# A change to a kernel

A Trainium2 kernel in Tile. Each change is traced through the code before it is run; then its result is given, and at the end why.

## The inputs

From the reference program:

~~~python
D_MODEL = 1024
BATCH = 1
SEQ = 256
DEPTH = 1
SSM_GROUP = 16
SSM_STATE = 64
SSM_WIDTH = D_MODEL // 2
SSM_GROUPS = SSM_WIDTH // SSM_GROUP
HEAD_DIM = 64
N_HEADS = D_MODEL // HEAD_DIM
N_KV = N_HEADS // 4
HPG = N_HEADS // N_KV
ATTN_WIDTH = N_HEADS * HEAD_DIM
KV_WIDTH = N_KV * HEAD_DIM
CMP_BLOCK = 32
CMP_STRIDE = 16
CMP_HIDDEN = 4 * HEAD_DIM
SLC_BLOCK = 64
SLC_TOPK = 16
WINDOW = 512
Q_CHUNK = 64
FORCED_SCORE = 1e4
IN_WIDTH = ATTN_WIDTH + 6 * KV_WIDTH + 3 * N_HEADS + SSM_WIDTH + 2 * D_MODEL
N_GROUPS = 4
EXP_PER_GROUP = 8
N_EXPERTS = N_GROUPS * EXP_PER_GROUP
TOPK_IN_GROUP = 2
D_EXPERT = D_MODEL // 4
MOE_BLOCK = 128
EPS = 1e-6
NEG = -1e30
GRID_W = 64
CTX_LEN = 256
NA_HEADS = 8
NA_WIN_R = 8
NA_WIN_C = 16
GQA_HEADS = 8
GQA_KV_HEADS = 2
Q_BLOCK = 128
ROPE_THETA = 10000.0
N_EXPERTS_2 = 32
TOP_K = 4
D_FF = D_MODEL
SWIGLU_LIMIT = 7.0
SWIGLU_ALPHA = 1.702
EXPERT_BLOCK = 128
NORM_EPS = 1e-6
NA_WIDTH = NA_HEADS * HEAD_DIM
IN_COLS = sum(IN_SPLITS)
def setup_inputs(seed=0):
    out = dict(first_inputs(seed))
    for name, value in second_inputs(seed + 1).items():
        if name != "x":
            out[name + "_2"] = value
    return out
def setup_inputs(seed=0):
    import zlib
    import numpy as np
    out = dict(_drawn_inputs(seed))
    spreads = {}
    factors = {'ada_b': 2.86,
     'norm1_g': 8.0,
     'ssm_lam_re': 8.0,
     'ssm_lam_im': 3.211,
     'ssm_log_dt': 3.302,
     'ssm_b_re': 4.525,
     'ssm_b_im': 6.224,
     'ssm_c_re': 5.281,
     'ssm_c_im': 4.282,
     'nsa_cmp_pos': 8.0,
     'norm2_g': 2.701,
     'moe_b_group': 8.0,
     'moe_b_expert': 7.041,
     'g_pre_mix_2': 2.766,
     'g_post_ffn_2': 4.008,
     'rpb_2': 4.691,
     'g_qnorm_2': 4.212,
     'g_knorm_2': 6.384,
     'b_router_2': 3.074,
     'b_gu_2': 8.0,
     'b_dn_2': 8.0}
    for name, (base, spread) in spreads.items():
        noise = np.random.default_rng([zlib.crc32(name.encode()), seed]).standard_normal(out[name].shape)
        drawn = base * np.exp(spread * noise) if base else spread * noise
        out[name] = __import__('jax').numpy.asarray(drawn.astype(out[name].dtype))
    for name, factor in factors.items():
        out[name] = (out[name] * factor).astype(out[name].dtype)
    return out
~~~

## The kernel

This version passes the check below. Parts that the changes do not touch are left out, as marked.

~~~python
import math
from collections import deque
from contextlib import ExitStack
import numpy as np
import concourse.bass as bass
import concourse.bacc as bacc
import concourse.tile as tile
from concourse import mybir
from concourse.bass import ds
from concourse.bass_utils import run_bass_kernel_spmd
F32 = mybir.dt.float32
I32 = mybir.dt.int32
U32 = mybir.dt.uint32
AF = mybir.ActivationFunctionType
ALU = mybir.AluOpType
AX = mybir.AxisListType
PSUM = bass.MemoryType.PSUM
P = 128
D = 1024
T = 256
NEG = -1e30
NR1 = 3
NR2 = 3
MAGIC = 1.5 * 2.0 ** 23
def shape_constants():
# ... lines 26 to 31 left out
    parts["iota"] = np.tile(np.arange(T), (P, 1))
# ... lines 33 to 54 left out
def bcast(ap, shape):
    return ap.to_broadcast(shape)
def backwards(ap):
    dims = [list(x) for x in ap.ap]
    step, n = dims[-1]
    return bass.AP(tensor=ap.tensor, offset=ap.offset + step * (n - 1), ap=dims[:-1] + [[-step, n]])
class Ring:
    def __init__(self, eng, pieces):
        self.eng = eng
        self.pieces = pieces
        self.index = {key: i for i, (key, _) in enumerate(pieces)}
        self.tiles = {}
        self.free = deque()
        self.limit = {}
        self.loaded = 0
        self.used = 0
    def add(self, pool, n, until=None):
        self.limit[id(pool)] = len(self.pieces) if until is None else self.index[until]
        self.free.extend([pool] * n)
        self._load()
    def _load(self):
        while self.loaded < len(self.pieces):
            self.free = deque(x for x in self.free if self.limit[id(x)] > self.loaded)
            if not self.free:
                break
            pool = self.free.popleft()
            key, loads = self.pieces[self.loaded]
            w = pool.tile([P, 4096], F32, tag="w", name=f"w{self.loaded}")
            for dst, src in loads(w):
                self.eng.dma_start(dst, src)
            self.tiles[key] = (w, pool)
            self.loaded += 1
    def get(self, key):
        return self.tiles[key][0]
    def done(self, n=1):
        for _ in range(n):
            self.free.append(self.tiles[self.pieces[self.used][0]][1])
            self.used += 1
        self._load()
def body(tc, a, off, stop=None, dump=None):
    nc = tc.nc
    with ExitStack() as es:
        _body(tc, nc, a, off, es, stop, dump)
def _body(tc, nc, a, off, es, stop, dump):
    V, S, G, PE = nc.vector, nc.scalar, nc.gpsimd, nc.tensor
    cst = es.enter_context(tc.tile_pool(name="cst", bufs=1, reuse_waits="tile"))
    psum = es.enter_context(tc.tile_pool(name="psum", bufs=1, space=PSUM))
    sm = es.enter_context(tc.tile_pool(name="sm", bufs=4, reuse_waits="tile"))
    def ps(tag, bufs, name=None):
        return psum.tile([P, 512], F32, tag=tag, bufs=bufs, name=name or tag)
    def mmps():
        return ps("mm", 3)
    def trps():
        return ps("tr", 2)
    C = cst.tile([P, sum(v[1] for v in off.values())], F32, name="C")
    def k(key):
        o, n = off[key]
        return C[:, o:o + n]
    def cols(w, c0, n):
        return w.rearrange("(p c) f -> p c f", p=P)[:, :, c0:c0 + n]
    def whole(src_of):
        return src_of
    def piece_cols(w, c0, n):
        return lambda t: [(t[:, :8 * n].rearrange("p (c f) -> p c f", c=8), cols(w, c0, n))]
# ... lines 119 to 122 left out
    def half(tag, v, h):
        pieces.append(((tag, v, h), piece_cols(ada if tag == "ada" else wmod, v * 1024 + h * 512, 512)))
    def win(key, c0, n=512):
        pieces.append((key, piece_cols(w_in, c0, n)))
# ... lines 127 to 149 left out
    def load_nwo(t, j):
        r = t.rearrange("p (g i f) -> p g i f", g=2, i=4)
        return [(r[64 * s:64 * s + 64, gp], nwo[s, :, gp, :, 512 * j:512 * j + 512]) for s in range(2) for gp in range(2)]
# ... lines 153 to 159 left out
    def load_gu1(t, e):
        r = t.rearrange("p (j c f) -> p j c f", j=2, c=8)
        return [(r[:, j], moe1[j][e].rearrange("(p c) f -> p c f", p=P)) for j in range(2)]
    def load_dn1(t, e):
        r = t.rearrange("p (j c f) -> p j c f", j=2, c=2)
        return [(r[:, j], moe1[2][e + j].rearrange("(p c) f -> p c f", p=P)) for j in range(2)]
# ... lines 166 to 197 left out
    ring = Ring(nc.sync, pieces)
    ringp = es.enter_context(tc.tile_pool(name="ring", bufs=5, reuse_waits="tile"))
    x1 = cst.tile([P, 2, D], F32, name="x1")
    sta = es.enter_context(ExitStack())
    pa = sta.enter_context(tc.tile_pool(name="pa", bufs=1, reuse_waits="tile"))
    hcp = es.enter_context(ExitStack())
    phc = hcp.enter_context(tc.tile_pool(name="phc", bufs=1, side="right"))
    hcT = phc.tile([P, 8, T], F32, tag="hc", name="hcT")
    scn = es.enter_context(ExitStack())
    psn = scn.enter_context(tc.tile_pool(name="psn", bufs=1, side="right", reuse_waits="tile"))
    stp = es.enter_context(ExitStack())
    pp = stp.enter_context(tc.tile_pool(name="pp", bufs=1, side="right", reuse_waits="tile"))
    ident = k("ident")
    Q = nc.sync
    def vec_pc(name, src):
        t = cst.tile([P, 8], F32, name="v_" + name)
        Q.dma_start(t, src.rearrange("(p c) -> p c", p=P))
        return t
    lam = pp.tile([16, 2, P], F32, name="lam")
    ldt = pp.tile([16, 2], F32, name="ldt")
    braw = pp.tile([P, 2, 16, 16], F32, name="braw")
    craw = pp.tile([P, 2, 4, 64], F32, name="craw")
    dcol = psn.tile([P, 4], F32, name="dcol")
    cx = pp.tile([P, 2, D], F32, name="cx")
    posr = psn.tile([32, P], F32, name="posr")
    w2 = psn.tile([P, 2, 2, 64], F32, name="w2")
    gkb = cst.tile([P, 64], F32, name="gkb")
    gqb = cst.tile([P, 64], F32, name="gqb")
    ab = cst.tile([P, 6, 8], F32, name="ab")
    bm = cst.tile([P, 6, 8], F32, name="bm_")
# ... lines 228 to 249 left out
    def const_col(v, name):
        t = cst.tile([P, 1], F32, name=name)
        V.memset(t, v)
        return t
# ... lines 254 to 257 left out
    sh3 = cst.tile([P, 8, 2], F32, name="sh3")
    sc3 = cst.tile([P, 8, 2], F32, name="sc3")
    sh4 = cst.tile([P, 8, 1], F32, name="sh4")
    gc = cst.tile([P, 4, 8, 1], F32, name="gc")
    sh2 = cst.tile([P, 8, 1], F32, name="sh2")
    sc2 = cst.tile([P, 8, 1], F32, name="sc2")
    A2 = cst.tile([P, 8], F32, name="A2")
    sc4 = cst.tile([P, 8, 1], F32, name="sc4")
    A4 = cst.tile([P, 8], F32, name="A4")
    iota = k("iota")
    def router_weights(ws, bs, name):
        F = sum(w.shape[1] for w in ws)
        w = cst.tile([P, 8, F], F32, name="rw" + name)
        b = cst.tile([P, F], F32, name="rb" + name)
        o = 0
        for wp, bp in zip(ws, bs):
            f = wp.shape[1]
            Q.dma_start(w[:, :, o:o + f], wp.rearrange("(p c) f -> p c f", p=P))
            Q.dma_start(b[:, o:o + f], bass.AP(tensor=bp.tensor, offset=bp.offset, ap=[[0, P], [1, f]]))
            o += f
        return w, b
    def fold_router(w, b, A, sh):
        F = w.shape[2]
        pt = mmps()
        for c in range(8):
            PE.matmul(pt[:, :F], bcast(sh[:, c], [P, P]), w[:, c, :], start=(c == 0), stop=(c == 7))
        V.tensor_tensor(b, b, pt[:, :F], op=ALU.add)
        G.tensor_tensor(w, w, bcast(A[:, :, None], [P, 8, F]), op=ALU.mult)
# ... lines 286 to 293 left out
    def silu_into(dst, src, n):
        th = sm.tile([P, 8], F32, name="th")
        S.activation(th, src, AF.Tanh, scale=0.5)
        h = sm.tile([P, 8], F32, name="hx")
        V.tensor_scalar(h, src, 0.5, None, op0=ALU.mult)
        V.scalar_tensor_tensor(dst, bcast(th[:, :, None], [P, 8, n]), 1.0, bcast(h[:, :, None], [P, 8, n]),
                               op0=ALU.add, op1=ALU.mult)
    def in_order():
        return tc.manual_schedule(engines={mybir.EngineType.PE, mybir.EngineType.Activation, mybir.EngineType.DVE})
    ordered = es.enter_context(ExitStack())
    ordered.enter_context(in_order())
    cs = cst.tile([P, 8, 32], F32, name="cs")
    silu_into(cs, ctile, 32)
    cs2 = cst.tile([P, 8, 32], F32, name="cs2")
    silu_into(cs2[:, :, 0:16], c2t, 16)
    silu_into(cs2[:, :, 16:32], cct, 16)
    def mod_rows(key, lhs, pool=None):
        w = ring.get(key).rearrange("p (c f) -> p c f", c=8)
        pt = mmps()
        for c in range(8):
            j = c % 4
            PE.matmul(pt[32 * j:32 * j + 32, :], lhs[:, c, :], w[:, c, :], start=(c < 4), stop=(c >= 4), tile_position=(0, 32 * j))
        ring.done()
        rows = (pool or sm).tile([P, 512], F32, tag="modrows", bufs=2 if pool else 1, name="rows")
        S.copy(rows, pt)
        return rows
    def pick(pt, h, rows, sel=None):
        sel = k("ecol") if sel is None else sel
        n = sel.shape[1]
        rv = rows.rearrange("q (p c) -> q c p", c=8)
        for c in range(8):
            PE.matmul(pt[64 * h:64 * h + 64, n * c:n * c + n], rv[:, c, :], sel, start=True, stop=True, tile_position=(0, 64 * h))
    def add_bias(dst, pt, bias):
        n = dst.shape[2]
        V.tensor_tensor(dst, pt[:, :8 * n].rearrange("p (c n) -> p c n", c=8), bcast(bias[:, :, None], [dst.shape[0], 8, n]), op=ALU.add)
    def mod_half(tag, v, h, dst, bias, sel=None):
        r = slice(64 * h, 64 * h + 64)
        pt = trps()
        pick(pt, h, mod_rows((tag, v, h), cs if tag == "ada" else cs2), sel)
        add_bias(dst[r], pt[r], bias[r])
    def mod_pc(tag, v, dst, bias, sel=None):
        for h in range(2):
            mod_half(tag, v, h, dst, bias, sel)
    def expand(cols, dst):
        dv = dst.rearrange("q (p c) -> q c p", c=8)
        for h in range(2):
            pt = mmps()
            for c in range(4):
                PE.matmul(pt[:, P * c:P * c + P], bcast(cols[:, 4 * h + c:4 * h + c + 1], [P, P]), ident, start=True, stop=True)
            S.copy(dv[:, 4 * h:4 * h + 4], pt.rearrange("q (c p) -> q c p", c=4))
    def rstd_of(src, n, name, keep=None):
        pool = keep or sm
        tag = name if keep else ""
        r2 = pool.tile([P, n], F32, tag=f"rt{n}" + tag, name="rt" + name)
        for i in range(n):
            rstd_row(src[:, i], r2[:, i:i + 1], name + str(i))
        return r2
    def rstd_row(src, dst, name):
        ss = sm.tile([P, 2], F32, tag="ss", name="ss" + name)
        for h in range(2):
            S.activation(ps("o", 1), src[:, 512 * h:512 * h + 512], AF.Square, accum_out=ss[:, h:h + 1])
        V.tensor_tensor(ss[:, 0:1], ss[:, 0:1], ss[:, 1:2], op=ALU.add)
        V.tensor_scalar(ss[:, 0:1], ss[:, 0:1], 1.0 / D, 1e-6, op0=ALU.mult, op1=ALU.add)
        G.tensor_tensor(dst, ss[:, 0:1], mhalf, op=ALU.pow)
# ... lines 358 to 371 left out
    ctab = [psn.tile([P, 4, T], F32, tag=f"ct{b}", name=f"ct{b}") for b in range(4)]
    stab = [psn.tile([P, 4, T], F32, tag=f"st{b}", name=f"st{b}") for b in range(4)]
    par = psn.tile([P, 4, 16], F32, name="par")
    BT = psn.tile([P, 4, 2, P], F32, name="BT")
    CT = psn.tile([P, 2, 16, 32], F32, name="CT")
    hT = pa.tile([P, 8, T], F32, name="hT")
    def exact_exp(dst, src, shape, tag):
        def tl(nm, dt=F32):
            return pp.tile(shape, dt, name=f"{tag}_{nm}")
# ... lines 381 to 396 left out
    def sincos(sin_dst, cos_dst, turns, tmp):
        V.tensor_scalar(tmp, turns, MAGIC, -MAGIC, op0=ALU.add, op1=ALU.add)
        V.tensor_tensor(turns, turns, tmp, op=ALU.subtract)
        tp = float(np.float32(2 * math.pi) * np.float32(1 - 2.0 ** -23))
        S.activation(sin_dst, turns, AF.Sin, scale=tp)
        V.scalar_tensor_tensor(tmp, turns, -1.0, turns, op0=ALU.mult, op1=ALU.max)
        S.activation(cos_dst, tmp, AF.Sin, scale=-tp, bias=halfpi[:tmp.shape[0]])
    dt = pp.tile([16, 2], F32, name="dt")
    exact_exp(dt, ldt, [16, 2], "e1")
    prm = pp.tile([16, 4, P], F32, name="prm")
    tmp = pp.tile([16, 8, P], F32, tag="prt", name="prt")
    dtb = bcast(dt[:, :, None], [16, 2, 64])
    def v2(x):
        return x.rearrange("i (s q) -> i s q", s=2)
# ... lines 411 to 437 left out
    def tables(b):
        tn = pp.tile([P, 4, T], F32, tag="tn", bufs=2, name="tn")
        t2 = pp.tile([P, 4, T], F32, tag="t2", bufs=1, name="t2")
        G.tensor_tensor(tn, bcast(k("iota")[:, None, :], [P, 4, T]), bcast(par[:, 1, 4 * b:4 * b + 4, None], [P, 4, T]), op=ALU.mult)
        sincos(stab[b], ctab[b], tn, t2)
    def scan_weights():
        bd = pp.tile([P, 2, 16, 32], F32, tag="prt", name="bd")
        G.memset(bd, 0.0)
        bt = pp.tile([P, 4, 16, 16], F32, tag="t2", bufs=1, name="bt")
        def crb(j):
            return bcast(par[:, 2 + j, :, None], [P, 16, 16])
# ... lines 449 to 469 left out
    sh1 = cst.tile([P, 8, 1], F32, name="sh1")
    sc1 = cst.tile([P, 8, 1], F32, name="sc1")
# ... lines 472 to 488 left out
    A1 = cst.tile([P, 8], F32, name="A1")
# ... lines 490 to 492 left out
    def proj_T(w, c0, pt, o=0, x=None, n=8):
        x = hT if x is None else x
        for c in range(n):
            PE.matmul(pt[:, o:o + T], w[:, c, c0:c0 + 128], x[:, c, :], start=(c == 0), stop=(c == n - 1))
    def proj(w, c0, ncol, pt, n_t, x=None):
        x = hT if x is None else x
        for c in range(8):
            PE.matmul(pt[:, :ncol], x[:, c, 128 * n_t:128 * n_t + 128], w[:, c, c0:c0 + ncol], start=(c == 0), stop=(c == 7))
    def wv(key, c=8):
        w = ring.get(key)
        return w.rearrange("p (c f) -> p c f", c=c)
    tables(0)
    uT = psn.tile([P, 4, T], F32, name="uT")
# ... lines 506 to 521 left out
    pb = sta.enter_context(tc.tile_pool(name="pb", bufs=1, reuse_waits="tile"))
    pw = scn.enter_context(tc.tile_pool(name="pw", bufs=2, side="right", reuse_waits="tile"))
    yT = pa.tile([P, 4, T], F32, name="yT")
    def gelu(dst, src, shape):
        sq = pw.tile([P, 2, T], F32, tag="rot2", bufs=1, name="gsq")[:, 0, :]
        S.activation(sq, src, AF.Square)
        V.tensor_scalar(sq, sq, 0.044715, 1.0, op0=ALU.mult, op1=ALU.add)
        V.tensor_tensor(sq, sq, src, op=ALU.mult)
        S.activation(sq, sq, AF.Tanh, scale=math.sqrt(2.0 / math.pi))
        V.tensor_scalar(sq, sq, 0.5, 0.5, op0=ALU.mult, op1=ALU.add)
        V.tensor_tensor(dst, sq, src, op=ALU.mult)
    def scan_block(b):
        py = ps("o", 1)
        for i4 in range(4):
# ... lines 536 to 543 left out
            t1 = pw.tile([P, 2, T], F32, tag="rot1", bufs=3, name="rot1")
            t2 = pw.tile([P, 2, T], F32, tag="rot2", bufs=1, name="rot2")
# ... lines 546 to 549 left out
            z = pw.tile([P, 2, T], F32, tag="z", name="z")
# ... lines 551 to 553 left out
            s = pw.tile([P, 2, T], F32, tag="rot1", bufs=3, name="s")
# ... lines 555 to 560 left out
        yb = pw.tile([P, T], F32, tag="yb", bufs=1, name="yb")
# ... lines 562 to 578 left out
    def project_q(gp):
        w = wv(("q", gp))
        for i2 in range(2):
            pt = mmps()
            for ii in range(2):
                i = 2 * i2 + ii
                for c in range(8):
                    for s in range(2):
                        PE.matmul(pt[64 * s:64 * s + 64, T * ii:T * ii + T], w[:, c, 256 * s + 64 * i:256 * s + 64 * i + 64], hT[:, c, :],
                                  start=(c == 0), stop=(c == 7), tile_position=(0, 64 * s))
            S.copy(qT[:, 4 * gp + 2 * i2:4 * gp + 2 * i2 + 2, :], pt.rearrange("p (b t) -> p b t", b=2))
        ring.done()
    kz = pb.tile([P, 2, 4, T], F32, name="kz")
    vt = pb.tile([P, 2, 2, T], F32, name="vt")
    kcz = pb.tile([P, 4, 32], F32, name="kcz")
    vcz = pb.tile([P, 4, 4, 64], F32, name="vcz")
    qT = pb.tile([P, 8, T], F32, tag="qT", name="qT")
    gts = pb.tile([P, 2, 48], F32, name="gts")
    G.memset(kz, 0.0)
    G.memset(kcz, 0.0)
    pcp = scn.enter_context(tc.tile_pool(name="pcp", bufs=1, side="right", reuse_waits="tile"))
    pt = trps()
    PE.transpose(pt[:, :32], posr, ident[:32, :32])
    posT = pcp.tile([P, 32], F32, name="posT")
# ... lines 603 to 613 left out
    kx = psn.tile([P, 2, 4, P], F32, tag="ct0", name="kx")
    msc = psn.tile([P, D], F32, tag="st0", name="msc")
# ... lines 616 to 629 left out
    for j in range(4):
        lks.append(pcp.tile([P, 4, 16], F32, name=f"lk{j}"))
# ... lines 632 to 680 left out
    pt_ = att.enter_context(tc.tile_pool(name="patt", bufs=1, side="right", reuse_waits="tile"))
# ... lines 682 to 684 left out
    pcm = pt_.tile([P, 2, 16, 32], F32, name="pcm")
    cneg = pt_.tile([P, 2, 32], F32, name="cneg")
    cmp01 = k("cmp01").rearrange("p (n f) -> p n f", n=2)
    V.tensor_scalar(cneg, cmp01, -NEG, NEG, op0=ALU.mult, op1=ALU.add)
    for n in range(2):
# ... lines 690 to 699 left out
        mx = sm.tile([P, 16], F32, tag="cmx", bufs=2, name="cmx")
# ... lines 701 to 703 left out
        su = sm.tile([P, 16], F32, tag="csu", bufs=2, name="csu")
# ... lines 705 to 709 left out
    pcT = pt_.tile([P, 4, T], F32, name="pcT")
# ... lines 711 to 717 left out
    attnT = pt_.tile([P, 8, T], F32, name="attnT")
    for blk in range(8):
        gp, i = divmod(blk, 4)
        po = ps("o", 1)
        for s in range(2):
# ... lines 723 to 725 left out
            for br in range(2):
# ... lines 727 to 729 left out
                e = pw.tile([P, 384], F32, tag="att_e", bufs=3, name="e")
                mx = sm.tile([P, 2], F32, tag="mx", bufs=4, name="mx")
# ... lines 732 to 734 left out
                su = sm.tile([P, 2], F32, tag="su", bufs=4, name="su")
# ... lines 736 to 745 left out
                eT = pw.tile([P, 384], F32, tag="att_t", bufs=3, name="eT")
                S.copy(eT, pt2[:, :384])
                PE.matmul(out, vt[:, 0, br, 64 * g:64 * g + 64], eT[:, :T], start=(br == 0), stop=False, tile_position=(0, 64 * s))
                PE.matmul(out[:, P:], vt[:, 1, br, 64 * g:64 * g + 64], eT[:, T:], start=False, stop=False, tile_position=(0, 64 * s))
            PE.matmul(out, vcz[:, g, i, :], pcT[:, g, :], start=False, stop=True, tile_position=(0, 64 * s))
        V.tensor_copy(attnT[:, blk, :], po[:, :T])
    if stop == "att":
        nc.sync.dma_start(dump["attnT"], attnT); return
    g1b = sta.enter_context(tc.tile_pool(name="pg1", bufs=1, reuse_waits="tile")).tile([P, D], F32, name="g1b")
    expand(gc[:, 0, :, 0], g1b)
    pm = sta.enter_context(tc.tile_pool(name="pm", bufs=1, reuse_waits="tile"))
    sg = pm.tile([P, 16, T], F32, name="sg")
    for j in range(4):
        if j < 2:
            mod_half("ada", 4, j, sc2, ab[:, 4])
        else:
            mod_half("ada", 5, j - 2, gc[:, 1], ab[:, 5])
        w = wv(("mg", j))
        for b2 in range(2):
# ... lines 765 to 769 left out
            V.tensor_scalar(sg[:, m:m + 2, :], sg[:, m:m + 2, :], 0.5, 0.5, op0=ALU.mult, op1=ALU.add)
        ring.done()
    mod_half("wmod", 0, 0, sh3, bm[:, 0], k("esel"))
    V.scalar_tensor_tensor(A2, sc2[:, :, 0], 1.0, g2n, op0=ALU.add, op1=ALU.mult)
    fold_router(wA1, cb1, A2, sh2)
    ssmT = pm.tile([P, 4, T], F32, name="ssmT")
    w = wv("glu", 8)
    for b2 in range(2):
# ... lines 778 to 780 left out
        th = pt_.tile([P, 2, T], F32, tag="gth", bufs=1, name="gth")
        S.activation(th, pt.rearrange("p (b t) -> p b t", b=2), AF.Tanh, scale=0.5)
        V.tensor_scalar(th, th, 0.5, 0.5, op0=ALU.mult, op1=ALU.add)
        V.tensor_tensor(ssmT[:, 2 * b2:2 * b2 + 2, :], th, yT[:, 2 * b2:2 * b2 + 2, :], op=ALU.mult)
    ring.done()
    mT = pb.tile([P, 8, T], F32, tag="qT", name="mT")
    w = wv("swo", 4)
    for b2 in range(4):
# ... lines 789 to 792 left out
        V.tensor_tensor(mT[:, m:m + 2, :], pt.rearrange("p (b t) -> p b t", b=2), sg[:, 8 + m:10 + m, :], op=ALU.mult)
    ring.done()
    mod_half("wmod", 0, 1, sh3, bm[:, 0], k("esel"))
    for j in range(2):
        w = wv(("nwo", j))
        for b2 in range(2):
# ... lines 799 to 803 left out
            G.tensor_tensor(mT[:, m:m + 2, :], mT[:, m:m + 2, :], sg[:, m:m + 2, :], op=ALU.add)
        ring.done()
        mod_half("wmod", 1, j, sc3, bm[:, 1], k("esel"))
    V.scalar_tensor_tensor(sc3, sc3, 1.0, bcast(gpre[:, :, None], [P, 8, 2]), op0=ALU.add, op1=ALU.mult)
# ... lines 808 to 810 left out
    for n in range(2):
        for j in range(2):
# ... lines 813 to 816 left out
            tm = pt_.tile([P, 512], F32, tag="ytmp", bufs=2, name="ytmp")
            V.tensor_tensor(tm, pt, g1b[:, o], op=ALU.mult)
            V.tensor_tensor(x1[:, n, o], x1[:, n, o], tm, op=ALU.add)
    ring.done(2)
    att.close()
    sta.close()
# ... lines 823 to 825 left out
    ringq = rq.enter_context(tc.tile_pool(name="ringq", bufs=NR1, reuse_waits="tile"))
    ring.add(ringq, NR1, "ka")
    m1 = es.enter_context(ExitStack())
    p1 = m1.enter_context(tc.tile_pool(name="p1", bufs=1, reuse_waits="tile"))
    r1 = es.enter_context(ExitStack())
    pr = r1.enter_context(tc.tile_pool(name="pr", bufs=1, reuse_waits="tile"))
    rstd2 = p1.tile([P, 2], F32, name="rstd2")
    W1 = p1.tile([P, 2, 32], F32, name="W1")
    posm1 = p1.tile([P, 2, 32], F32, name="posm1")
    cnt1 = p1.tile([P, 32], F32, name="cnt1")
    def rs(shape, name, dt=F32):
        return pr.tile(shape, dt, name=name)
    def logits(n, x, rstd, wA, cb, dst):
        F = wA.shape[2]
        xv = x[:, n].rearrange("t (p c) -> t c p", c=8)
        xr = pr.tile([P, 8, P], F32, tag="xr", bufs=2, name="xr")
        for h in range(2):
            pt = trps()
            for c in range(4):
                PE.transpose(pt[:, P * c:P * c + P], xv[:, 4 * h + c, :], ident)
            (S.copy if h else V.tensor_copy)(xr[:, 4 * h:4 * h + 4, :], pt.rearrange("p (c t) -> p c t", c=4))
        rstd_row(x[:, n], rstd[:, n:n + 1], f"l{n}")
        pt = mmps()
# ... lines 849 to 851 left out
    def slots_of(M, posm, cnt):
        pt = trps()
        PE.matmul(pt[:, 0:32], k("before"), M[:, 0], start=True, stop=True)
        PE.matmul(pt[:, 32:64], k("ones"), M[:, 0], start=True, stop=False)
        PE.matmul(pt[:, 32:64], k("before"), M[:, 1], start=False, stop=True)
        PE.matmul(pt[:, 64:96], k("ones"), M[:, 0], start=True, stop=False)
        PE.matmul(pt[:, 64:96], k("ones"), M[:, 1], start=False, stop=True)
        V.scalar_tensor_tensor(posm, pt[:, :64].rearrange("p (n f) -> p n f", n=2), 1.0, M, op0=ALU.add, op1=ALU.mult)
        V.tensor_scalar(posm, posm, -1.0, None, op0=ALU.add)
        V.tensor_copy(cnt, pt[:, 64:96])
    M1 = rs([P, 2, 32], "M1")
    lg = rs([P, 2, 40], "lg")
    for n in range(2):
# ... lines 865 to 875 left out
        V.tensor_copy(f8, i8)
        V.tensor_scalar(goh, iota[:, 0:4], f8[:, 0:1], None, op0=ALU.is_equal)
        V.tensor_scalar(goh, goh, -NEG, NEG, op0=ALU.mult, op1=ALU.add)
        ev = rs([P, 4, 8], f"ev{n}")
# ... lines 880 to 887 left out
        oh = rs([P, 2, 32], f"oh{n}")
        V.tensor_tensor(oh, bcast(iota[:, None, 0:32], [P, 2, 32]), bcast(f8b[:, 0:2, None], [P, 2, 32]), op=ALU.is_equal)
        V.tensor_tensor(M1[:, n], oh[:, 0], oh[:, 1], op=ALU.add)
        V.tensor_scalar(sc[:, 0:1], t8[:, 0:1], -1.0, None, op0=ALU.mult)
# ... lines 892 to 900 left out
    nx1 = p1.tile([1, 8], I32, name="nx1")
    qm = rs([1, 8], "qm")
    V.tensor_reduce(qm, cnt1[0:1, :].rearrange("p (q e) -> p q e", e=4), axis=AX.X, op=ALU.max)
    V.tensor_scalar(qm, qm, 1.0, -1.0, op0=ALU.max, op1=ALU.add)
    V.tensor_copy(nx1, qm)
    V.tensor_scalar(nx1, nx1, 5, None, op0=ALU.arith_shift_right)
    big1 = p1.tile([1, 1], I32, name="big1")
    V.tensor_reduce(big1, nx1, axis=AX.X, op=ALU.max)
    if stop == "r1":
        for nm, t in (("W1", W1), ("posm1", posm1), ("cnt1", cnt1)):
            nc.sync.dma_start(dump[nm], t)
        nc.sync.dma_start(dump["nx1"], nx1)
        return
    r1.close()
    w1s = es.enter_context(ExitStack())
    acc = p1.tile([P, 2, D], F32, name="acc")
    pw1 = w1s.enter_context(tc.tile_pool(name="pw1", bufs=1, reuse_waits="tile"))
    xv1 = x1.rearrange("t n (p c) -> t n c p", c=8)
    def all_tokens(pool, rstd, A, sh):
        hT = pool.tile([P, 8, T], F32, name="hTf")
        for n in range(2):
            xn = pool.tile([P, D], F32, tag="xnf", name="xnf")
# ... lines 923 to 933 left out
    def gather1(q, slots, tag):
        Sm = pw1.tile([P, 2, 4, 32], F32, tag="Sm", name="Sm")
        Sw = pw1.tile([P, 2, 4, 32], F32, tag="Sw", name="Sw")
        e4 = slice(4 * q, 4 * q + 4)
        for n in range(2):
            V.tensor_tensor(Sm[:, n], bcast(posm1[:, n, e4, None], [P, 4, 32]), bcast(slots[:, None, :], [P, 4, 32]), op=ALU.is_equal)
            V.tensor_tensor(Sw[:, n], Sm[:, n], bcast(W1[:, n, e4, None], [P, 4, 32]), op=ALU.mult)
            V.tensor_scalar(Sm[:, n], Sm[:, n], rstd2[:, n:n + 1], None, op0=ALU.mult)
        xT = pw1.tile([P, 8, P], F32, tag="xT" + tag, bufs=1 if tag else 2, name="xT")
        for c2 in range(2):
            pt = ps("sc", 2)
            for cc in range(4):
                c = 4 * c2 + cc
                for n in range(2):
                    PE.matmul(pt[:, P * cc:P * cc + P], xv1[:, n, c, :], Sm[:, n].rearrange("p e s -> p (e s)"),
                              start=(n == 0), stop=(n == 1))
            for cc in range(4):
                c = 4 * c2 + cc
                if cc % 2:
                    S.activation(xT[:, c], pt[:, P * cc:P * cc + P], AF.Identity, scale=A2[:, c:c + 1], bias=sh2[:, c])
                else:
                    V.tensor_scalar(xT[:, c], pt[:, P * cc:P * cc + P], A2[:, c:c + 1], sh2[:, c], op0=ALU.mult, op1=ALU.add)
        pt = trps()
        for n in range(2):
            PE.transpose(pt[:, P * n:P * n + P], Sw[:, n].rearrange("p e s -> p (e s)"), ident)
        sT = pw1.tile([P, 2, P], F32, tag="sT" + tag, bufs=1 if tag else 2, name="sT")
        S.copy(sT, pt[:, :T].rearrange("p (c s) -> p c s", c=2))
        return xT, sT
    def up1(q, xT, tag):
        pg = mmps()
        for c in range(8):
            for j in range(4):
                w = ring.get(("gu1", 4 * q + j)).rearrange("p (j c f) -> p c j f", j=2, c=8)
                PE.matmul(pg[32 * j:32 * j + 32, :].rearrange("p (j f) -> p j f", j=2), xT[:, c, 32 * j:32 * j + 32], w[:, c],
                          start=(c == 0), stop=(c == 7), tile_position=(0, 32 * j))
        act = pw1.tile([P, 256], F32, tag="act", name="act")
        S.activation(act, pg[:, :256], AF.Silu)
        V.tensor_tensor(act, act, pg[:, 256:], op=ALU.mult)
        return act
    def turn1(act, tag):
        pt = trps()
        av = act.rearrange("s (p c) -> s c p", c=2)
        for c in range(2):
            PE.transpose(pt[:, P * c:P * c + P], av[:, c, :], ident)
        aT = pw1.tile([P, 2, P], F32, tag="aT" + tag, name="aT")
        S.copy(aT, pt[:, :T].rearrange("p (c s) -> p c s", c=2))
        return aT
    def down1(q, aT, sT, first):
        for h in range(2):
            pd = mmps()
            for c in range(2):
                for j in range(4):
                    w = ring.get(("dn1", 4 * q + j // 2 * 2)).rearrange("p (j c f) -> p j c f", j=2, c=2)
                    PE.matmul(pd[32 * j:32 * j + 32, :], aT[:, c, 32 * j:32 * j + 32], w[:, j % 2, c, 512 * h:512 * h + 512],
                              start=(c == 0), stop=(c == 1), tile_position=(0, 32 * j))
            y = pw1.tile([P, 512], F32, tag="y1", bufs=2, name="y1")
            S.copy(y, pd)
            for n in range(2):
                pc = ps("sc", 2)
                PE.matmul(pc, sT[:, n, :], y, start=True, stop=True)
                o = acc[:, n, 512 * h:512 * h + 512]
                if first:
                    V.tensor_copy(o, pc)
                else:
                    V.tensor_tensor(o, o, pc, op=ALU.add)
    nxt = gather1(0, iota[:, 0:32], "")
    cxo = es.enter_context(ExitStack())
    pcx = cxo.enter_context(tc.tile_pool(name="pcx", bufs=1, side="right", reuse_waits="tile"))
    kac = pcx.tile([P, 4, T], F32, name="kac")
    vac = pcx.tile([P, 2, 512], F32, name="vac")
    kbc = pcx.tile([P, T], F32, name="kbc")
    vbc = pcx.tile([P, 2, P], F32, name="vbc")
    cxs = es.enter_context(ExitStack())
    pcw = cxs.enter_context(tc.tile_pool(name="pcw", bufs=1, side="right", reuse_waits="tile"))
    def head_norm(pv, nh, grow, dst, pool, tag, scale=1.0):
        sq = pool.tile([P, nh, 64], F32, tag=tag + "sq", name=tag + "sq")
        S.activation(sq, pv, AF.Square)
        ss = pool.tile([P, nh], F32, tag=tag + "ss", name=tag + "ss")
        V.tensor_reduce(ss, sq, axis=AX.X, op=ALU.add)
        V.tensor_scalar(ss, ss, 1.0 / 64, 1e-6, op0=ALU.mult, op1=ALU.add)
        r = pool.tile([P, nh], F32, tag=tag + "r", name=tag + "r")
        G.tensor_tensor(r, ss, bcast(mhalf, [P, nh]), op=ALU.pow)
        V.tensor_tensor(dst, pv, bcast(r[:, :, None], [P, nh, 64]), op=ALU.mult)
        V.scalar_tensor_tensor(dst, dst, scale, bcast(grow[:, None, :], [P, nh, 64]), op0=ALU.mult, op1=ALU.mult)
    def ctx0():
        w = wv(("ctx", 0))
        for b2 in range(2):
            pt = mmps()
            for b in range(2):
                proj_T(w, 128 * (2 * b2 + b), pt, 256 * b, x=hcT)
            S.copy(kac[:, 2 * b2:2 * b2 + 2, :], pt.rearrange("p (b t) -> p b t", b=2))
        ring.done()
    def ctx1():
        w = wv(("ctx", 1))
        for n in range(2):
            pt = mmps()
            proj(w, 0, 512, pt, n, x=hcT)
            S.copy(vac[:, n], pt)
        ring.done()
    def ctx2():
        w = ring.get(("ctx", 2))[:, :2048].rearrange("p (c f) -> p c f", c=8)
        for n in range(2):
            pt = mmps()
            proj(w, 0, 256, pt, n, x=hcT)
            S.copy(vbc[:, n], pt[:, P:T])
            kb_ = pcw.tile([P, 2, 64], F32, tag="kb_", name="kb_")
            head_norm(pt[:, :P].rearrange("p (h d) -> p h d", h=2), 2, gkb, kb_, pcw, "kc")
            pt = trps()
            PE.transpose(pt[:, :P], kb_.rearrange("p h d -> p (h d)"), ident)
            S.copy(kbc[:, P * n:P * n + P], pt[:, :P])
        ring.done()
    for q in range(8):
        if 2 <= q < 5:
            (ctx0, ctx1, ctx2)[q - 2]()
        xT, sT = nxt
        act = up1(q, xT, "")
        if q < 7:
            nxt = gather1(q + 1, iota[:, 0:32], "")
        down1(q, turn1(act, ""), sT, q == 0)
        nv = nc.values_load(nx1[0:1, q:q + 1], min_val=0, max_val=7, skip_runtime_bounds_check_because="at most 256 tokens")
        with tc.If(nv > 0):
            xTx, sTx = gather1(q, iota[:, 32:64], "x")
            down1(q, turn1(up1(q, xTx, "x"), "x"), sTx, False)
        ring.done(6)
    w1s.close()
    cxs.close()
    more = nc.values_load(big1, min_val=0, max_val=7, skip_runtime_bounds_check_because="at most 256 tokens")
    with tc.If(more > 1):
        with tc.tile_pool(name="pf1", bufs=1, reuse_waits="tile") as pf:
            hTf = all_tokens(pf, rstd2, A2, sh2[:, :, 0])
            wov = pf.tile([P, 2, 32], F32, name="wov")
            wtm = pf.tile([P, 2, 32], F32, name="wtm")
            V.scalar_tensor_tensor(wov, posm1, 64.0, W1, op0=ALU.is_ge, op1=ALU.mult)
            with tc.For_i(0, 32, 1) as e:
                for f in range(2):
                    wg = pf.tile([P, 8, 2, P], F32, tag="wg", name="wg")
                    wd = pf.tile([P, D], F32, tag="wd", name="wd")
# ... lines 1071 to 1073 left out
                    for n in range(2):
# ... lines 1075 to 1077 left out
                        av = pf.tile([P, P], F32, tag="fa", name="fa")
# ... lines 1079 to 1082 left out
                        avT = pf.tile([P, P], F32, tag="fat", name="fat")
# ... lines 1084 to 1091 left out
    g2b = p1.tile([P, D], F32, name="g2b")
# ... lines 1093 to 1102 left out
    pk = b2s.enter_context(tc.tile_pool(name="pk", bufs=1, reuse_waits="tile"))
    n0s = es.enter_context(ExitStack())
    pn = n0s.enter_context(tc.tile_pool(name="pn", bufs=1, reuse_waits="tile"))
    fgb = pn.tile([P, D], F32, name="fgb")
# ... lines 1107 to 1114 left out
    xn3 = pn.tile([P, 2, D], F32, name="xn3")
    for n in range(2):
        V.tensor_scalar(xn3[:, n], x1[:, n], r3[:, n:n + 1], None, op0=ALU.mult)
    hT = pk.tile([P, 8, T], F32, tag="hy", name="hT3")
# ... lines 1119 to 1121 left out
    pa2 = pa2s.enter_context(tc.tile_pool(name="pa2", bufs=1, side="right", reuse_waits="tile"))
    btab = pa2.tile([P, 8, 6, 64], F32, name="btab")
# ... lines 1124 to 1130 left out
    kaT = pa2.tile([P, 4, T], F32, name="kaT")
    w = wv("ka")
    for b2 in range(2):
# ... lines 1134 to 1136 left out
        S.copy(kaT[:, 2 * b2:2 * b2 + 2, :], pt.rearrange("p (b t) -> p b t", b=2))
    ring.done()
    qz = phc.tile([P, 4, 2, T], F32, tag="hc", name="qz")
    G.memset(qz, 0.0)
    w = wv("qa")
    for b2 in range(2):
# ... lines 1143 to 1145 left out
        for s in range(2):
            S.activation(qz[64 * s:64 * s + 64, 2 * b2:2 * b2 + 2, s, :].rearrange("p b (n t) -> p b n t", n=2),
                         backwards(pt[64 * s:64 * s + 64].rearrange("p (b n t) -> p b n t", b=2, n=2)), AF.Copy, scale=0.125)
    ring.done()
    va = pa2.tile([P, 2, 512], F32, name="va")
    w = wv("va")
    for n in range(2):
        pt = mmps()
        proj(w, 0, 512, pt, n, x=hT)
        S.copy(va[:, n], pt)
    ring.done()
    def rope(dst, src, nh, n, pool, tag):
        rc = k("rcos")[:, 64 * n:64 * n + 64]
        rsn = k("rsin")[:, 64 * n:64 * n + 64].rearrange("p (f r i) -> p f r i", f=2, r=2)
        t2 = pool.tile([P, nh, 2, 2, 16], F32, tag=tag + "t2", name=tag + "t2")
        sv = src.rearrange("p h (f r i) -> p h f r i", f=2, r=2)
        for r in range(2):
            for f in range(2):
                G.tensor_tensor(t2[:, :, f, r, :], sv[:, :, f, 1 - r, :], bcast(rsn[:, f, r, None, :], [P, nh, 16]), op=ALU.mult)
        V.tensor_tensor(src, src, bcast(rc[:, None, :], [P, nh, 64]), op=ALU.mult)
        V.tensor_tensor(dst, src, t2.rearrange("p h f r i -> p h (f r i)"), op=ALU.add)
    kbz = pa2.tile([P, 2, T], F32, name="kbz")
    kcz2 = pa2.tile([P, 2, T], F32, name="kcz2")
# ... lines 1169 to 1172 left out
    vb = pa2.tile([P, 2, P], F32, name="vb")
    w = ring.get("kvb")[:, :2048].rearrange("p (c f) -> p c f", c=8)
    for n in range(2):
# ... lines 1176 to 1178 left out
        kb_ = pa2.tile([P, 2, 64], F32, tag="kb2_", name="kb2_")
        head_norm(pt[:, :P].rearrange("p (h d) -> p h d", h=2), 2, gkb, kb_, pa2, "kx")
        kr_ = pa2.tile([P, 2, 64], F32, tag="kr_", name="kr_")
# ... lines 1182 to 1184 left out
        for s in range(2):
            S.copy(kbz[64 * s:64 * s + 64, s, P * n:P * n + P], pt[64 * s:64 * s + 64, :P])
    ring.done()
    qbT = pa2.tile([P, 4, T], F32, name="qbT")
    w = wv("qb")
    for n in range(2):
        pt = mmps()
        proj(w, 0, 512, pt, n, x=hT)
        qb_ = pa2.tile([P, 8, 64], F32, tag="qb_", name="qb_")
        head_norm(pt.rearrange("p (h d) -> p h d", h=8), 8, gqb, qb_, pa2, "qx", 0.125)
        qr_ = pa2.tile([P, 4, 2, 64], F32, tag="qr_", name="qr_")
# ... lines 1196 to 1200 left out
        S.copy(qbT[:, :, P * n:P * n + P], pt.rearrange("p (i t) -> p i t", i=4))
    ring.done()
    oaT = pk.tile([P, 4, T], F32, name="oaT")
    obT = pk.tile([P, 4, T], F32, name="obT")
    paw = pa2s.enter_context(tc.tile_pool(name="paw", bufs=2, side="right", reuse_waits="tile"))
    def finish(e, su, n, vals, out, s):
        V.reciprocal(su, su)
        V.tensor_scalar(e, e, su, None, op0=ALU.mult)
        pt2 = trps()
        for j in range(4):
            PE.transpose(pt2[:, P * j:P * j + P], e[:, P * j:P * j + P], ident)
        eT = paw.tile([P, 512], F32, tag="eT", name="eT")
        S.copy(eT, pt2)
        for j in range(4):
            PE.matmul(out, vals[j], eT[:, P * j:P * j + P], start=(j == 0), stop=(j == 3), tile_position=(0, 64 * s))
    def att_a(b):
        po = ps("o", 1)
        for s in range(2):
            h = 2 * b + s
            for n in range(2):
# ... lines 1221 to 1224 left out
                e = paw.tile([P, 512], F32, tag="e", bufs=3, name="e")
                mx = sm.tile([P, 2], F32, tag="mx", bufs=4, name="mx")
                j0 = 0 if n else 2
                V.tensor_tensor_reduce(e[:, :T], pt[:, :T], btab[:, h, j0:j0 + 4, :].rearrange("p j c -> p (j c)"), 1.0, -3e38,
                                       op0=ALU.add, op1=ALU.max, accum_out=mx[:, 0:1])
# ... lines 1230 to 1232 left out
                su = sm.tile([P, 2], F32, tag="su", bufs=4, name="su")
                S.activation(e[:, :T], e[:, :T], AF.Exp, bias=mx[:, 0:1], accum_out=su[:, 0:1])
                S.activation(e[:, T:], pt[:, T:], AF.Exp, bias=mx[:, 0:1], accum_out=su[:, 1:2])
                V.tensor_tensor(su[:, 0:1], su[:, 0:1], su[:, 1:2], op=ALU.add)
                vals = [(va if j < 2 else vac)[:, j % 2, 64 * h:64 * h + 64] for j in range(4)]
                finish(e, su[:, 0:1], n, vals, po[64 * s:64 * s + 64, P * n:P * n + P], s)
        V.tensor_copy(oaT[:, b, :].rearrange("p (n t) -> p n t", n=2), backwards(po[:, :T].rearrange("p (n t) -> p n t", n=2)))
    def att_b(b):
        po = ps("o", 1)
        for s in range(2):
            h = 2 * b + s
            g, i = divmod(h, 4)
            for n in range(2):
# ... lines 1246 to 1249 left out
                e = paw.tile([P, 512], F32, tag="e", bufs=3, name="e")
                mx = sm.tile([P, 2], F32, tag="mx", bufs=4, name="mx")
                V.tensor_reduce(mx[:, 0:1], pt, axis=AX.X, op=ALU.max)
                V.tensor_scalar(mx[:, 0:1], mx[:, 0:1], -1.0, None, op0=ALU.mult)
                su = sm.tile([P, 2], F32, tag="su", bufs=4, name="su")
                S.activation(e, pt, AF.Exp, bias=mx[:, 0:1], accum_out=su[:, 0:1])
                vals = [(vb if j < 2 else vbc)[:, j % 2, 64 * g:64 * g + 64] for j in range(4)]
                finish(e, su[:, 0:1], n, vals, po[64 * s:64 * s + 64, P * n:P * n + P], s)
        V.tensor_copy(obT[:, b, :], po[:, :T])
# ... lines 1259 to 1267 left out
    gtb = pk.tile([P, D], F32, name="gtb")
# ... lines 1269 to 1275 left out
    psg = b2s.enter_context(tc.tile_pool(name="psg", bufs=1, side="right", reuse_waits="tile"))
    sg = psg.tile([P, 16, T], F32, name="sg2")
# ... lines 1278 to 1298 left out
    y = pk.tile([P, 2, D], F32, tag="hy", name="y2")
# ... lines 1300 to 1317 left out
    ringr = es.enter_context(tc.tile_pool(name="ringr", bufs=NR2, reuse_waits="tile"))
    ring.add(ringr, NR2)
    p2 = es.enter_context(tc.tile_pool(name="p2", bufs=1, reuse_waits="tile"))
    acc = p2.tile([P, 2, D], F32, name="acc2")
    W2 = p2.tile([P, 2, 32], F32, name="W2")
    posm2 = p2.tile([P, 2, 32], F32, name="posm2")
    cnt2 = p2.tile([P, 32], F32, name="cnt2")
    nx2 = p2.tile([1, 32], I32, name="nx2")
    bgu = p2.tile([P, 512], F32, name="bgu")
    bdn = p2.tile([64, 512], F32, name="bdn")
# ... lines 1328 to 1330 left out
    pr = r2.enter_context(tc.tile_pool(name="pr2", bufs=1, side="right", reuse_waits="tile"))
    r4 = p2.tile([P, 2], F32, name="r4")
    lg2 = pr.tile([P, 2, 32], F32, name="lg2")
    for n in range(2):
        logits(n, x1, r4, wA2, cb2, lg2[:, n])
    M2 = pr.tile([P, 2, 32], F32, name="M2")
    for n in range(2):
        t8 = pr.tile([P, 8], F32, tag="u8", bufs=2, name="u8")
        i8 = pr.tile([P, 8], U32, tag="j8", bufs=2, name="j8")
        f8 = pr.tile([P, 8], F32, tag="f8", bufs=2, name="f8_")
# ... lines 1341 to 1343 left out
        sc = pr.tile([P, 8], F32, tag="sc8", bufs=2, name="sc8")
# ... lines 1345 to 1348 left out
        oh = pr.tile([P, 4, 32], F32, tag="oh4", bufs=2, name="oh4")
# ... lines 1350 to 1354 left out
    qm2 = pr.tile([1, 32], F32, name="qm2")
# ... lines 1356 to 1358 left out
    big2 = p2.tile([1, 1], I32, name="big2")
# ... lines 1360 to 1368 left out
    pw2 = w2s.enter_context(tc.tile_pool(name="pw2", bufs=1, reuse_waits="tile"))
    xv = x1.rearrange("t n (p c) -> t n c p", c=8)
    G.memset(acc, 0.0)
    def gather2(e, ne, slots, tag):
        w = 64 * ne
        Sm = pw2.tile([P, 2, ne, 64], F32, tag="Sm2" + tag, name="Sm2")
        Sw = pw2.tile([P, 2, ne, 64], F32, tag="Sw2" + tag, name="Sw2")
# ... lines 1376 to 1380 left out
        xT = pw2.tile([P, 8, w], F32, tag="xT2" + tag, bufs=1 if tag else 2, name="xT2")
# ... lines 1382 to 1396 left out
        sT = pw2.tile([w, 2, P], F32, tag="sT2" + tag, bufs=1 if tag else 2, name="sT2")
# ... lines 1398 to 1412 left out
    def act2(pg):
        g = pw2.tile([P, 512], F32, tag="g2", name="g2")
        V.tensor_scalar(g, pg[0], 7.0, None, op0=ALU.min)
        sgm = pw2.tile([P, 512], F32, tag="s2", name="s2")
        S.activation(sgm, g, AF.Sigmoid, scale=1.702)
        l = pw2.tile([P, 512], F32, tag="l2", name="l2")
        V.tensor_scalar(l, pg[1], 7.0, -7.0, op0=ALU.min, op1=ALU.max)
        V.scalar_tensor_tensor(l, l, 1.0, g, op0=ALU.add, op1=ALU.mult)
        V.tensor_tensor(l, l, sgm, op=ALU.mult)
        return l
    def turn2(l):
        pt = trps()
        for i in range(4):
            PE.transpose(pt[:, P * i:P * i + P], l[:, P * i:P * i + P], ident)
        aT = pw2.tile([P, 4, 2, 64], F32, tag="aT2", name="aT2")
        S.copy(aT, pt.rearrange("p (i j s) -> p i j s", i=4, j=2))
        return aT
    def down2(e, aT, y):
        pd = mmps()
        for j in range(2):
            r = 2 * e + j
            PE.matmul(pd[64 * j:64 * j + 64, :], bcast(ident[:64, r:r + 1], [64, 64]), bdn, start=True, stop=False, tile_position=(0, 64 * j))
        for f in range(8):
            w = ring.get(("dn", e, f // 4)).rearrange("p (c f) -> p c f", c=4)[:, f % 4]
            for j in range(2):
                PE.matmul(pd[64 * j:64 * j + 64, :], aT[:, f % 4, f // 4, :], w[:, 512 * j:512 * j + 512], start=False, stop=(f == 7),
                          tile_position=(0, 64 * j))
        for j in range(2):
            S.copy(y[:, 512 * j:512 * j + 512], pd[64 * j:64 * j + 64, :])
    def scatter2(y, sT):
        for n in range(2):
            for h in range(2):
                pc = ps("sc", 2)
                PE.matmul(pc, sT[:, n, :], y[:, 512 * h:512 * h + 512], start=True, stop=True)
                o = acc[:, n, 512 * h:512 * h + 512]
                V.tensor_tensor(o, o, pc, op=ALU.add)
# ... lines 1449 to 1451 left out
    for e in range(32):
        odd = e % 2
        xT, sT = cur
        if not odd:
            y = pw2.tile([P, D], F32, tag="yy2", name="yy2")
# ... lines 1457 to 1465 left out
        nv = nc.values_load(nx2[0:1, e:e + 1], min_val=0, max_val=3, skip_runtime_bounds_check_because="at most 256 tokens")
        with tc.If(nv > 0):
            xTx, sTx = gather2(e, 1, iota[:, 64:128], "x")
            yx = pw2.tile([64, D], F32, tag="yx2", name="yx2")
# ... lines 1470 to 1475 left out
    with tc.If(more > 1):
        with tc.tile_pool(name="pf2", bufs=1, reuse_waits="tile") as pf:
            hTf = all_tokens(pf, r4, A4, sh4[:, :, 0])
            wov = pf.tile([P, 2, 32], F32, name="wov")
            wtm = pf.tile([P, 2, 32], F32, name="wtm")
            V.scalar_tensor_tensor(wov, posm2, 128.0, W2, op0=ALU.is_ge, op1=ALU.mult)
            with tc.For_i(0, 32, 1) as e:
                bd_ = pf.tile([1, D], F32, tag="fbd", name="fbd")
                nc.sync.dma_start(bd_, a["b_dn_2"][0][ds(e, 1), :])
                def add_out(lhs, rhs, n, h):
                    pd = mmps()
                    PE.matmul(pd, lhs, rhs, start=True, stop=True)
                    o = acc[:, n, 512 * h:512 * h + 512]
                    V.scalar_tensor_tensor(o, pd, wov[:, n, 0:1], o, op0=ALU.mult, op1=ALU.add)
# ... lines 1490 to 1492 left out
                for f in range(8):
                    wg = pf.tile([P, 8, 2, P], F32, tag="wg", name="wg")
                    wd = pf.tile([P, D], F32, tag="wd", name="wd")
                    bg = pf.tile([1, 2, P], F32, tag="fbg", name="fbg")
# ... lines 1497 to 1501 left out
                    for n in range(2):
# ... lines 1503 to 1506 left out
                        g = pf.tile([P, P], F32, tag="fg", name="fg")
                        V.tensor_scalar(g, pg[:, :P], 7.0, None, op0=ALU.min)
                        sgm = pf.tile([P, P], F32, tag="fs", name="fs")
                        S.activation(sgm, g, AF.Sigmoid, scale=1.702)
                        l = pf.tile([P, P], F32, tag="fl", name="fl")
# ... lines 1512 to 1516 left out
                        lT = pf.tile([P, P], F32, tag="flt", name="flt")
# ... lines 1518 to 1522 left out
    pe_ = es.enter_context(tc.tile_pool(name="pe", bufs=1, reuse_waits="tile"))
    gt2b = pe_.tile([P, D], F32, name="gt2b")
# ... lines 1525 to 1530 left out
_INS = [
# ... lines 1532 to 1538 left out
def kernel(**inputs):
    nc = bacc.Bacc("TRN2", target_bir_lowering=False, num_devices=1)
    consts, off = shape_constants()
    arrays = {f"in_{n}": np.ascontiguousarray(inputs[n]) for n in _INS}
    arrays["in_consts"] = consts
    aps = {n[3:]: nc.dram_tensor(n, v.shape, mybir.dt.from_np(v.dtype), kind="ExternalInput").ap() for n, v in arrays.items()}
    aps["out"] = nc.dram_tensor("out", (1, T, D), F32, kind="ExternalOutput").ap()
    with tile.TileContext(nc) as tc:
        body(tc, aps, off)
    r = run_bass_kernel_spmd(nc, [arrays], core_ids=[0])
    return r.results[0]["out"]
~~~

## The check

Each version is built for the chip and then run in the instruction-level simulator with its race detector on. The run must end, and the outputs must be finite and agree with the reference within bounds. A version can fail by a data race, a semaphore race, a deadlock, NaN or inf, wrong values, a read of memory that it has not written, or a refusal by the build. The simulator fills memory that was never written with NaN and refuses most reads of bytes that still belong to an earlier tile. Tile gives a tile its slot at its first write; tiles of one tag take their slots in the order in which the code first writes them, while other ready work may be reordered; a deadlock over slots is found when the kernel is built. The race detector takes semaphore waits and drains, with what follows from them, as order. Queue order serves between TensorE's matmuls and transposes, except in the row-tile case below; on another engine it does not order a compute instruction's write after an earlier compute instruction's read, whatever the distance. It also counts as data races, when nothing orders them, two engines on one PSUM bank and 32-partition quadrant, reads included; two matmuls from different row tiles of one tiling mode into one bank and quadrant; and two Pool instructions in which different Q7 cores both read or both write the same 16 partitions, the cores being counted from each operand's start partition. A wait on an engine's compute instruction covers its earlier compute instructions. Most reads of SBUF or PSUM bytes last written under another tensor's name are refused, padding included.

## Change 1, to the kernel above

~~~diff
--- before.py
+++ after.py
@@ -931,7 +931,7 @@
                     V.tensor_scalar(hT[:, cc, P * n:P * n + P], pt[:, P * c:P * c + P], A[:, cc:cc + 1], sh[:, cc:cc + 1],
                                     op0=ALU.mult, op1=ALU.add)
         return hT
-    def gather1(q, slots, tag):
+    def gather1(q, slots, tag, sT=None):
         Sm = pw1.tile([P, 2, 4, 32], F32, tag="Sm", name="Sm")
         Sw = pw1.tile([P, 2, 4, 32], F32, tag="Sw", name="Sw")
         e4 = slice(4 * q, 4 * q + 4)
@@ -956,7 +956,8 @@
         pt = trps()
         for n in range(2):
             PE.transpose(pt[:, P * n:P * n + P], Sw[:, n].rearrange("p e s -> p (e s)"), ident)
-        sT = pw1.tile([P, 2, P], F32, tag="sT" + tag, bufs=1 if tag else 2, name="sT")
+        if sT is None:
+            sT = pw1.tile([P, 2, P], F32, tag="sT", bufs=2, name="sT")
         S.copy(sT, pt[:, :T].rearrange("p (c s) -> p c s", c=2))
         return xT, sT
     def up1(q, xT, tag):
@@ -966,18 +967,16 @@
                 w = ring.get(("gu1", 4 * q + j)).rearrange("p (j c f) -> p c j f", j=2, c=8)
                 PE.matmul(pg[32 * j:32 * j + 32, :].rearrange("p (j f) -> p j f", j=2), xT[:, c, 32 * j:32 * j + 32], w[:, c],
                           start=(c == 0), stop=(c == 7), tile_position=(0, 32 * j))
-        act = pw1.tile([P, 256], F32, tag="act", name="act")
+        act = pw1.tile([P, 256], F32, tag="act" + tag, name="act")
         S.activation(act, pg[:, :256], AF.Silu)
         V.tensor_tensor(act, act, pg[:, 256:], op=ALU.mult)
         return act
-    def turn1(act, tag):
+    def turn1(act, aT):
         pt = trps()
         av = act.rearrange("s (p c) -> s c p", c=2)
         for c in range(2):
             PE.transpose(pt[:, P * c:P * c + P], av[:, c, :], ident)
-        aT = pw1.tile([P, 2, P], F32, tag="aT" + tag, name="aT")
         S.copy(aT, pt[:, :T].rearrange("p (c s) -> p c s", c=2))
-        return aT
     def down1(q, aT, sT, first):
         for h in range(2):
             pd = mmps()
@@ -1047,14 +1046,20 @@
             (ctx0, ctx1, ctx2)[q - 2]()
         xT, sT = nxt
         act = up1(q, xT, "")
+        aTx = pw1.tile([P, 2, P], F32, tag="aTx", name="aTx")
+        sTx = pw1.tile([P, 2, P], F32, tag="sTx", name="sTx")
+        nv = nc.values_load(nx1[0:1, q:q + 1], min_val=0, max_val=7, skip_runtime_bounds_check_because="at most 256 tokens")
+        with tc.If(nv > 0):
+            turn1(up1(q, gather1(q, iota[:, 32:64], "x", sTx)[0], "x"), aTx)
+        ring.done(4)
         if q < 7:
             nxt = gather1(q + 1, iota[:, 0:32], "")
-        down1(q, turn1(act, ""), sT, q == 0)
-        nv = nc.values_load(nx1[0:1, q:q + 1], min_val=0, max_val=7, skip_runtime_bounds_check_because="at most 256 tokens")
+        aT = pw1.tile([P, 2, P], F32, tag="aT", name="aT")
+        turn1(act, aT)
+        down1(q, aT, sT, q == 0)
         with tc.If(nv > 0):
-            xTx, sTx = gather1(q, iota[:, 32:64], "x")
-            down1(q, turn1(up1(q, xTx, "x"), "x"), sTx, False)
-        ring.done(6)
+            down1(q, aTx, sTx, False)
+        ring.done(2)
     w1s.close()
     cxs.close()
     more = nc.values_load(big1, min_val=0, max_val=7, skip_runtime_bounds_check_because="at most 256 tokens")
~~~

### Trace

1. The hunks in order.
 - `gather1` gains `sT=None`. The copy into `sT` goes to a caller's tile or to a fresh one of tag "sT", bufs 2.
 - The tag "act" becomes `"act" + tag`, so "actx" is a new [P, 256] slot.
 - `turn1` takes `aT` from the caller and returns nothing.
 - In the q loop, `aTx` and `sTx` ([P, 2, P], tags "aTx" and "sTx") are named before the first If. That If holds the extra gather, up and turn. `ring.done(4)` follows it, then `gather1(q + 1)`, main turn and down, a second If with the extra `down1`, and `ring.done(2)`.

2. Names and calls. `gather1(0, iota[:, 0:32], "")` and `gather1(q + 1, iota[:, 0:32], "")` give no `sT`, so they make the "sT" tile. The extra call passes `sTx`; `[0]` picks xT, of tag "xTx", bufs 1. Both `turn1` calls pass a tile as the second argument. `up1` gets "" or "x". Nothing is left unbound.

3. The life of main `act`. At q = 0, `act = up1(q, xT, "")` writes tag "act" (one slot), and its reader `turn1(act, aT)` now comes after the first If. Does the extra `up1` ask for the same slot while it is held? With the old tag it would: "act" would be requested inside the If while the held tile's reader came later, a cycle if `in_order()` still holds here. The line `tag="act" + tag` sends the extra one to "actx". At q = 1 "act" is wanted after q = 0's `turn1`, which is earlier on PE. Closed by the rename.

4. The other tags, over the trips.
 - "sT", bufs 2: at q = 0 the tile from `gather1(0)` is live until `down1(0)`, and `gather1(1)` takes the second slot. At q = 1, `gather1(2)` needs slot one, whose last reader is `down1(0)`, already earlier on PE. At q = 7 no gather is made.
 - "xT", bufs 2: `up1(q)` is the last reader, earlier than `gather1(q + 1)`.
 - "Sm" and "Sw", one slot each: extra gather q, then main gather q + 1, each finished by matmuls or transposes inside its own gather.
 - "aT": written in `turn1(act, aT)`, read by `down1`, requested again one trip later.
 - "y1", "xTx": consumed inside the same branch or call as before.
 No first write waits on a reader that stands later in PE, ACT or DVE order.

5. `aTx` and `sTx` cross two Ifs. Can the second read what the first did not write? Both test the same `nv`, loaded once from `nx1[0:1, q:q + 1]`, and `nx1` is not rewritten in the loop. If nv = 0 neither branch runs; if nv = 1 the first runs `S.copy(sT, ...)` and `S.copy(aT, ...)` over all [P, 2, P], and the second reads them as `aTx`, `sTx`, under the same tile objects. The next request for either tag is at q + 1 in its first If, after the readers in the second If of q. Between the two Ifs, `gather1(q + 1)` and the main turn and down write "sT", "xT", "Sm", "Sw", "aT" and "y1", never these tags. The reads are PE matmuls on ACT copies; dependencies through tile access histories supply those waits. What the builder does with a tile first written in one If and read in another is not shown by a printed line, so it bears only on confidence.

6. The ring. `done(4)` frees `pieces[used]` four times and then loads. Are these the gu1 pieces? The list of pieces is in lines left out, so the order per q is not seen; gu1 four times and then dn1 twice is the order in which the body consumes them. On that order, q = 0 retires gu1 0 to 3 after both `up1` calls have been traced, so no later access touches them. `down1` gets ("dn1", 0) and ("dn1", 2) from `self.tiles`, still held; the second `down1` reads them too, and only then comes `ring.done(2)`. At q = 2, `ctx0` retires its own piece first, as before. At q = 7 the total is 4 + 2, so the count stays 6 per trip.

7. Can the new early loads block? With 5 + NR1 = 8 slots, six belong to trip q and two to what follows. The DMAs issued at `done(4)` wait for PE reads in `up1`, including those in the first If; those reads need only pieces loaded earlier. The dn1 DMAs of q precede them on the sync queue. No cycle forms.

8. PSUM. "mm" has 3 banks, "tr" 2, "sc" 2. Main `pg` is drained by `S.activation(act, ...)` and the `V.tensor_tensor` before the If. The extra `pg`, `pt` and the "sc" tiles are drained inside the branch. No PSUM tile lives across an If boundary. Column tiles at `(0, 32 * j)` write separate quadrants, with each group's `start` on its own quadrant, as the Trainium skill on PSUM allows for groups in different quadrants of one bank.

9. Numbers. `down1(q, aT, sT, q == 0)` still comes before the extra `down1(..., False)`, so at q = 0 `V.tensor_copy(o, pc)` initialises `acc` before any add. The extra slots still use `iota[:, 32:64]` and experts 4q to 4q + 3. Addition order per element of `acc` is the same as before.

10. Space. New bytes: "actx", 256 × 4 = 1024. "aTx" and "sTx" existed already. pw1 becomes Sm 1024, Sw 1024, xT 8192, xTx 4096, sT 2048, sTx 1024, act 1024, actx 1024, aT 1024, aTx 1024, y1 4096, which is 25600. With pcw (two 512-byte tiles and two tiny ones, about 1088) that is about 26688. After both close, `pf1` stands over the same base: hTf 8192, xnf 4096, wov and wtm 512, wg 8192, wd 4096, fa and fat 1024, at least 26112. That already fits, so at most about 576 bytes per partition are new at the peak. The total cannot be formed, because `shape_constants` and several cst tiles are left out. The question stays open by that small amount.

11. Weighing. No printed line gives a cycle, a stale read or a changed value. The riskiest new access is PE in the second If reading `aTx` and `sTx` written by ACT in the first; the shared `nv` and the one-slot tags requested again only at q + 1 close it. What remains is the unseen space total, about 576 bytes past a known fit, the unseen piece order, and the builder's handling of tiles across Ifs. The forecast is a pass.

Verdict before the run: it passes the check (chance of passing: 77 in 100).

### Result

The version passed the check.

## Why change 1 passed

A near version deadlocked:

~~~text
DeadlockException: Deadlock detected!
Tile qz_5583 (needed by I-5584, InstMemset from kernel.py::1145) is waiting for a slot of tag 'hc' of pool 'phc' (bufs=1); all of that tag's slots are held by hcT_75.
Tile act_3254 (needed by I-3181, BassTileConditionalBlock from kernel.py::1052) is waiting for a slot of tag 'act' (without tag= or offset=, a tile's tag is its name) of pool 'pw1' (bufs=1); all of that tag's slots are held by act_3169.
Tile w43_3261 (needed by I-3262, InstDMACopy from kernel.py::84) is waiting for a slot of tag 'w' of pool 'ring' (bufs=5); all of that tag's slots are held by w35_2767, w36_2819, w37_2832, w38_2903, w39_2906.
[cut]
~~~

From that version to this one:

~~~diff
--- before.py
+++ after.py
@@ -968,5 +968,5 @@
                 PE.matmul(pg[32 * j:32 * j + 32, :].rearrange("p (j f) -> p j f", j=2), xT[:, c, 32 * j:32 * j + 32], w[:, c],
                           start=(c == 0), stop=(c == 7), tile_position=(0, 32 * j))
-        act = pw1.tile([P, 256], F32, tag="act", name="act")
+        act = pw1.tile([P, 256], F32, tag="act" + tag, name="act")
         S.activation(act, pg[:, :256], AF.Silu)
         V.tensor_tensor(act, act, pg[:, 256:], op=ALU.mult)
~~~

The riskiest place is the main `act`. `act = up1(q, xT, "")` fills the single "act" slot, and its last reader, the transposes in `turn1(act, aT)`, now stands after the first If. Inside that If `up1(..., "x")` asks for another activation tile. `tag="act" + tag` gives that one "actx", so the If needs nothing that only a later instruction frees.

The near version differs only in that line and shows what it prevents. Its message says `act_3254`, needed by I-3181, the conditional block, waits for the one slot of tag 'act', held by `act_3169`. By the code, `act_3169` is the main tile (likely, since the message does not name its reader), released only after the transposes behind the block. The block waits for the later reader, and that reader's `trps()` tile is first written after those of the block, so by the order within the tag it comes after the block: a cycle. The `qz_5583` and `w43_3261` lines are likely its followers, work queued behind it.

The rule comes from the code and the message: a tile's slot is free only after its last access, here a read, and a block counts as one unit. The old kernel kept one tag safely because `down1(q, turn1(act, ""), sT, q == 0)` stood before the If. The pair `aTx`, `sTx` is written and read under the same `nv`, in one-slot tags not requested again until the next trip.

On a chip. No chip run of this version is shown, and a pass in the simulator leaves that open.

The trace in hindsight. The forecast was right, and step 3 decided it: it found the held "act" slot and the rename that closes it, the cycle the near version's message shows. The sums recount: 25600 for pw1, 26112 for the listed pf1 tiles, 576 between them with pcw added. Steps 6 and 7 rested on the piece order, which is in left-out lines; step 3's `in_order()` also rests on whether left-out lines end that schedule before the loop. The pass settles three open doubts: the space in step 10, the piece order as far as the build needs it, and tiles written in one If and read in another. Whether the simulator took the nv > 0 branch is not shown.

To carry over. When a conditional block is moved between a tile's write and its last reader, check every tag first written inside the block: a one-slot tag shared with the still-held tile makes the block wait for a reader that comes after it.
